# Latent block with gated conv, expert routing, attention, cross-attention, gated FFN

A Trainium2 kernel in Tile, and a series of changes to it. Each change is traced through the code, then its result is given.

The kernel carries a residual of 1024 channels by 256 tokens through a gated convolution, expert routing, a pooling and self-attention mixer, cross-attention and a gated feed-forward. Weights arrive by `nc.sync` DMA, most of them in the five slots of `wr`; ScalarE and VectorE split each projection weight into `hi` and `lo` parts, and TensorE sums three products per chunk in a PSUM bank of `pb` or `pacc`. `Pipe(3)` records the work in a software pipeline: a weight's split begins when its entry is added, its matmuls and its post are recorded when it is popped, and `later` puts work off by a few pops. Tiles of one tag share a fixed number of slots, and a slot passes on once every reader of the earlier tile has finished. The semaphores between engines are generated from the recorded reads and writes.

## The inputs

The reference program's inputs, by name, type and shape:

~~~text
x: float32 [1, 256, 1024]
c: float32 [1, 1024]
ctx: float32 [1, 256, 1024]
c_ctx: float32 [1024]
ada_w: float32 [1, 1024, 6144]
ada_b: float32 [1, 6144]
norm_g: float32 [1, 2, 1024]
sc_w_in: float32 [1, 1024, 3072]
sc_conv: float32 [1, 3, 1024]
sc_w_out: float32 [1, 1024, 1024]
hy_w_in: float32 [0, 1024, 3072]
hy_conv: float32 [0, 3, 3072]
hy_f_w1: float32 [0, 33, 64]
hy_f_b1: float32 [0, 64]
hy_f_w2: float32 [0, 64, 64]
hy_f_b2: float32 [0, 64]
hy_f_w3: float32 [0, 64, 4096]
hy_sin_freq: float32 [0, 64]
hy_skip: float32 [0, 2, 1024]
hy_w_out: float32 [0, 1024, 1024]
at_w_qkv: float32 [0, 1024, 1536]
at_q_g: float32 [0, 128]
at_k_g: float32 [0, 128]
at_w_o: float32 [0, 1024, 1024]
moe_router: float32 [1, 1024, 16]
moe_w_gate: float32 [1, 16, 1024, 1024]
moe_w_up: float32 [1, 16, 1024, 1024]
moe_w_down: float32 [1, 16, 1024, 1024]
mem_2: float32 [1, 256, 1024]
norm_mix_g_2: float32 [1, 1024]
w_in_2: float32 [1, 1024, 2048]
pool_w_2: float32 [1, 4, 128, 128]
pool_scale_2: float32 [1, 512]
q_norm_g_2: float32 [1, 64]
k_norm_g_2: float32 [1, 64]
w_out_2: float32 [1, 1024, 1024]
norm_xattn_g_2: float32 [1, 1024]
norm_mem_g_2: float32 [1, 1024]
w_xq_2: float32 [1, 1024, 1024]
w_xkv_2: float32 [1, 1024, 2048]
xq_norm_g_2: float32 [1, 256]
xk_norm_g_2: float32 [1, 256]
w_xo_2: float32 [1, 1024, 1024]
norm_ffn_g_2: float32 [1, 1024]
w_up_2: float32 [1, 1024, 5632]
conv_w_2: float32 [1, 3, 5632]
conv_b_2: float32 [1, 5632]
w_down_2: float32 [1, 2816, 1024]
~~~

## The kernel

This version passes the check below. Parts that the changes do not touch are left out, as marked.

~~~python
from contextlib import ExitStack
import concourse.bass as bass
import concourse.tile as tile
from concourse import mybir
from concourse._compat import with_exitstack
from concourse.bass import ds, ts
F32 = mybir.dt.float32
F32R = mybir.dt.float32r
BF16 = mybir.dt.bfloat16
AF = mybir.ActivationFunctionType
ALU = mybir.AluOpType
AX = mybir.AxisListType
PSUM = bass.MemoryType.PSUM
P = 128
S = 256
D = 1024
KT = D // P
NE = 16
CAP = 32
DFF = 2816
NF = DFF // P
EPS = 1e-6
POOL_WINDOWS = (2, 4, 8, 16)
VECS = [
# ... lines 25 to 38 left out
VOFF = {}
# ... lines 40 to 43 left out
NVEC = _n
COFF = {"ident": 0, "iota": 128, "cos": 160, "sin": 288, "inv": 416, "mask": 480}
NCONST = 608
class Pipe:
    def __init__(self, lag):
        self.lag = lag
        self.q = []
        self.due = []
    def add(self, prep, pe, post=None):
        got = prep() if prep else None
        self.q.append([pe, post, got])
        if len(self.q) > 1:
            self._ready(self.q[-2])
        while len(self.q) > self.lag:
            self._pop()
    def _ready(self, e):
        if e[2] is not None and e[2][-1] is not None:
            e[2][-1]()
            e[2] = (*e[2][:-1], None)
    def job(self, fn, *a):
        self.add(None, lambda: fn(*a))
    def later(self, n, fn, *a):
        self.due.append([n, fn, a])
    def _pop(self):
# ... lines 68 to 79 left out
        for d in due:
            if d[0] <= 0:
                d[1](*d[2])
    def flush(self):
        while self.q:
            self._pop()
        while self.due:
            due, self.due = self.due, []
            for d in due:
                d[1](*d[2])
# ... lines 90 to 115 left out
):
# ... lines 117 to 119 left out
    cp = ctx.enter_context(tc.tile_pool(name="cp", bufs=1))
    wr = ctx.enter_context(tc.tile_pool(name="wr", bufs=5))
    sp = ctx.enter_context(tc.tile_pool(name="sp", bufs=3))
    pacc = ctx.enter_context(tc.tile_pool(name="pacc", bufs=4, space=PSUM))
    pb = ctx.enter_context(tc.tile_pool(name="pb", bufs=4, space=PSUM))
    sm = ctx.enter_context(tc.tile_pool(name="sm", bufs=2))
    pipe = Pipe(3)
    vec = cp.tile([P, NVEC], F32, name="vec")
    nc.scalar.dma_start(vec, vecs)
    resid = cp.tile([P, KT, S], F32, name="resid")
    nc.sync.dma_start(resid, xT)
    con = cp.tile([P, 480], F32, name="con")
    nc.scalar.dma_start(con, consts[:, 0:480])
    poolw = cp.tile([P, 4, P], F32, name="poolw")
    qkg = cp.tile([P, 4, 64], F32, name="qkg")
    def V(name, i=0, n=1):
        o = VOFF[name] + i
        return vec[:, o : o + n]
    def C(name, n, i=0):
        o = COFF[name] + i
        return con[:, o : o + n]
    gg = cp.tile([P, 2], F32, name="gg")
    nc.gpsimd.tensor_mul(gg, V("xq_norm_g_2", 0, 2), V("xk_norm_g_2", 0, 2))
    ident = C("ident", P)
    ones = cp.tile([P, 1], F32, name="ones")
    nc.gpsimd.memset(ones, 1.0)
    half = cp.tile([P, 16], F32, name="half")
    nc.gpsimd.memset(half, -0.5)
    identb = cp.tile([P, P], BF16, name="identb")
    nc.gpsimd.tensor_copy(identb, ident)
    maskb = cp.tile([P, P], BF16, name="maskb")
    def actA(n):
        return cp.tile([P, 2, KT, S], F32R, tag="actA", name=n)
    def actB(n):
        return cp.tile([P, 2, KT, S], F32R, tag="actB", name=n)
    def f(ap):
        return ap.bitcast(F32)
    uid = [0]
    def nm(s):
        uid[0] += 1
        return f"{s}_{uid[0]}"
    extra = []
    nload = [0]
    def load(src, pieces=1, cols=False):
        nload[0] += 1
        pool = extra[0] if extra and nload[0] % 6 == 0 else wr
        t = pool.tile([P, 4096], F32, tag=f"w_{pool.name}", name=nm("w"))
        t = t.rearrange("p (a b) -> p a b", b=src.shape[2])[:, 0 : src.shape[1]]
        n = src.shape[2 if cols else 1] // pieces
        for i in range(pieces):
            sl = (slice(None), slice(None), ts(i, n)) if cols else (slice(None), ts(i, n))
            nc.sync.dma_start(t[sl], src[sl])
        return t
    def load_cols(w, c0, pieces=1, cols=False):
        return load(w[:, c0 : c0 + 512].rearrange("(k p) n -> p k n", p=P), pieces, cols)
    def load_rows(w, r0, n=512, pieces=1):
        return load(w[r0 : r0 + n, :].rearrange("(k p) n -> p k n", p=P), pieces)
    def split_w(wap):
        a, b = wap.shape[1], wap.shape[2]
        hi = sp.tile([P, a, b], F32R, tag="whi", name=nm("whi"), bufs=4)
        lo = sp.tile([P, a, b], F32R, tag="wlo", name=nm("wlo"))
        nc.scalar.copy(hi, wap)
        return hi, lo, lambda: nc.vector.tensor_sub(lo, wap, f(hi))
    def bank(pool, n="b"):
        return pool.tile([P, 512], F32, tag=pool.name, name=nm(n))
    def products(ps, hi, lo, act, ks, k0, first, last, **kw):
        for part in (ks[:-1], ks[-1:]):
            for k in part:
                mm(ps, hi[:, k], act[:, 0, k0 + k], start=(first and k == ks[0]), stop=False, **kw)
                mm(ps, hi[:, k], act[:, 1, k0 + k], start=False, stop=False, **kw)
            for k in part:
                mm(ps, lo[:, k], act[:, 0, k0 + k], start=False, stop=(last and k == ks[-1]), **kw)
    def proj_chan(w, act, post, pool=None):
        pool = pool or pb
        box = []
        def pe(hi, lo):
            box.append(bank(pool)[:, 0:S])
            products(box[0], hi, lo, act, range(KT), 0, True, True)
        pipe.add(lambda: split_w(w), pe, lambda: post(box[0]))
    def proj_part(w, act, banks, ms, k0, post=None):
        n = w.shape[1]
        out = lambda m: banks[m % 4][:, ts(m // 4, S)]
        def pe(hi, lo):
            for i, m in enumerate(ms):
                products(
                    out(m), hi[:, :, ts(i, P)], lo[:, :, ts(i, P)], act, range(n), k0, k0 == 0 and m < 4, k0 + n == KT, skip_group_check=True
                )
        def fin():
            for m in ms:
                post(m, out(m))
        pipe.add(lambda: split_w(w), pe, fin if post else None)
    def proj_tok(w, act, post, pool=None):
        pool = pool or pb
        pss = []
        def piece(k2):
            def pe(hi, lo):
                if k2 == 0:
                    pss.extend(bank(pool) for _ in range(2))
                for i in range(2):
                    k = 2 * k2 + i
                    for t in range(2):
                        mm(pss[t], act[:, 0, k, ts(t, P)], hi[:, i], start=(k == 0), stop=False)
                        mm(pss[t], act[:, 1, k, ts(t, P)], hi[:, i], start=False, stop=False)
                for i in range(2):
                    k = 2 * k2 + i
                    for t in range(2):
                        mm(pss[t], act[:, 0, k, ts(t, P)], lo[:, i], start=False, stop=(k == KT - 1))
            def fin():
                if k2 == KT // 2 - 1:
                    for t in range(2):
                        post(t, pss[t])
            pipe.add(lambda: split_w(w[:, 2 * k2 : 2 * k2 + 2]), pe, fin)
        return [lambda k2=k2: piece(k2) for k2 in range(KT // 2)]
    def square(src):
        sq = sm.tile([P, S], F32, tag="sq", name=nm("sq"))
        nc.scalar.activation(sq, src, AF.Square)
        return sq
    def add_square(total, src, first):
        if first:
            nc.scalar.activation(total, src, AF.Square)
        else:
            nc.gpsimd.tensor_add(total, total, square(src))
    def sum_sq(ssp, sq, first=True, last=True):
        for t in range(2):
            mm(ssp[:, t : t + 1], sq[:, ts(t, P)], ones, start=(first and t == 0), stop=last, skip_group_check=True)
    def rstd_of(ss, scale, n):
        a = sm.tile([P, n], F32, tag=f"rs_a{n}", name=nm("rsa"))
        nc.vector.tensor_scalar(a, ss, scale, EPS, ALU.mult, ALU.add)
        r = sm.tile([P, n], F32, tag=f"rs_r{n}", name=nm("rsr"))
        nc.gpsimd.tensor_tensor(r, a, half[:, 0:n], ALU.pow)
        return r
    def bcast_cols(ps, r):
        for t in range(2):
            mm(ps[:, ts(t, P)], r[:, t : t + 1].to_broadcast([P, P]), ident, start=True, stop=True)
    def rstd_bcast(r):
        ps = bank(pb)
        bcast_cols(ps[:, 0:S], r)
        rb = sm.tile([P, S], F32, tag="rb", name=nm("rb"), bufs=1)
        nc.vector.tensor_copy(rb, ps[:, 0:S])
        return rb
    def split_act(act, k, src):
        nc.scalar.copy(act[:, 0, k], src)
        nc.vector.tensor_sub(act[:, 1, k], src, f(act[:, 0, k]))
    def split_scaled(act, k, src, col):
        nc.scalar.activation(act[:, 0, k], src, AF.Copy, scale=col)
        def low():
            nc.vector.scalar_tensor_tensor(act[:, 1, k], src, col, f(act[:, 0, k]), ALU.mult, ALU.subtract)
        return low
    mcol = cp.tile([P, 48], F32, name="mcol")
    siluc = cp.tile([P, 8], F32, name="siluc")
# ... lines 270 to 272 left out
    mo = moe.enter_context(tc.tile_pool(name="mo", bufs=1))
    with (
        tc.tile_pool(name="pa", bufs=1) as pa,
        tc.tile_pool(name="pa2", bufs=2) as pa2,
        tc.tile_pool(name="wx", bufs=1) as wx,
    ):
        extra.append(wx)
        def ada_load(g, q, pieces=1):
            return load(ada_w[256 * q : 256 * q + 256, 2048 * g : 2048 * g + 2048].rearrange("(k p) n -> p k n", p=P), pieces)
        ada_ps = {}
        rows = {}
        def ada_piece(g, q, w):
# ... lines 285 to 296 left out
            if q == 3:
                rows[g] = pa2.tile([P, 512], F32, tag="rows", name=nm("rows"), bufs=1)
                nc.vector.tensor_copy(rows[g], ada_ps[g])
        def ada_turn(g):
            tp = bank(pacc, "adat")
            for b in range(4):
                nc.tensor.transpose(tp[:, ts(b, P)], rows[g][:, ts(b, P)], ident)
            nc.vector.tensor_add(
                mcol[:, 16 * g : 16 * g + 16].rearrange("p (j b) -> p j b", b=4),
                tp.rearrange("p (b j r) -> p j b r", b=4, j=4)[:, :, :, 0],
                V("ada_b", 16 * g, 16).rearrange("p (j b) -> p j b", b=4),
            )
        w_ada = [ada_load(0, q, 1 + q // 3) for q in range(4)]
        w_c0 = load_cols(sc_w_in, 1024, pieces=4, cols=True)
        mask = pa.tile([P, P], F32, name="mask")
        rtr = pa.tile([P, KT, NE], F32, name="rtr")
        xn = f(actB("xn")[:, 0])
        tot = pa2.tile([P, S], F32, tag="tot", name="tot0")
# ... lines 315 to 326 left out
        gm = pa.tile([P, 8], F32, name="gm1")
        nc.vector.scalar_tensor_tensor(gm, mcol[:, SC1 : SC1 + 8], 1.0, V("norm_g", 0, 8), ALU.add, ALU.mult)
        h = actA("h")
        def norm1():
            tt = {}
            for k in range(KT + 2):
                if k < KT:
                    nc.scalar.activation(h[:, 0, k], xn[:, k], AF.Identity, scale=gm[:, k : k + 1], bias=mcol[:, SH1 + k : SH1 + k + 1])
                    tt[k] = pa2.tile([P, S], F32, tag="ht", name=nm("ht"), bufs=3)
                    nc.gpsimd.tensor_scalar(tt[k], xn[:, k], gm[:, k : k + 1], mcol[:, SH1 + k : SH1 + k + 1], ALU.mult, ALU.add)
                if k >= 2:
                    nc.vector.tensor_sub(h[:, 1, k - 2], tt[k - 2], f(h[:, 0, k - 2]))
# ... lines 339 to 341 left out
        def post_c(m, ps):
            cs[m] = pa2.tile([P, S], F32, tag="c", name=nm("c"), bufs=4)
            nc.scalar.copy(cs[m], ps)
        pads = [pa.tile([P, S + 2], F32, name=f"pad{i}") for i in range(2)]
# ... lines 346 to 348 left out
        def post_v(m, ps):
            p = pads[m % 2]
            nc.vector.tensor_mul(p[:, 1 : S + 1], cs[m], ps)
            y = pa2.tile([P, S], F32, tag="y", name=nm("y"), bufs=4)
            nc.vector.tensor_scalar_mul(y, p[:, 0:S], V("sc_conv", m))
            for j in range(1, 3):
                nc.vector.scalar_tensor_tensor(y, p[:, j : j + S], V("sc_conv", 8 * j + m), y, ALU.mult, ALU.add)
            ys[m] = y
        def post_b(m, ps):
            if not z:
                z.append(actB("z"))
            zt = pa2.tile([P, S], F32, tag="zt", name=nm("zt"))
            nc.vector.tensor_mul(zt, ys[m], ps)
            split_act(z[0], m, zt)
        gm2 = pa.tile([P, 8], F32, name="gm2")
        rg = pa.tile([P, KT, NE], F32, name="rg")
        lbias = pa.tile([P, NE], F32, name="lbias")
        tot = pa2.tile([P, S], F32, tag="tot", name="tot1")
        psums = {}
        def post_lat(m, ps):
            nc.vector.scalar_tensor_tensor(resid[:, m], ps, mcol[:, G1 + m : G1 + m + 1], resid[:, m], ALU.mult, ALU.add)
            if m < KT - 1:
                add_square(tot, resid[:, m], m == 0)
            else:
                psums["sq"] = square(resid[:, m])
        def lat_logits(m):
            if m == 0:
                psums["lg"] = bank(pacc, "lg")
            for t in range(2):
                mm(
                    psums["lg"][:, ts(t, NE)],
                    resid[:, m, ts(t, P)],
                    rg[:, m],
                    start=(m == 0 and t == 0),
                    stop=(m == KT - 1),
                    skip_group_check=True,
                )
        def router_gain():
            nc.vector.scalar_tensor_tensor(gm2, mcol[:, SC2 : SC2 + 8], 1.0, V("norm_g", 8, 8), ALU.add, ALU.mult)
            nc.vector.tensor_mul(rg, rtr, gm2.rearrange("p (k e) -> p k e", e=1).to_broadcast([P, KT, NE]))
            lb = bank(pacc, "lb")
            for k in range(KT):
                mm(lb[:, 0:NE], mcol[:, SH2 + k : SH2 + k + 1].to_broadcast([P, P]), rtr[:, k], start=(k == 0), stop=(k == KT - 1))
            nc.vector.tensor_copy(lbias, lb[:, 0:NE])
            nc.gpsimd.tensor_copy(maskb, mask)
        def lat_end():
            psums["ss"] = bank(pacc, "ss")
            sum_sq(psums["ss"], tot, True, False)
            sum_sq(psums["ss"], psums["sq"], False, True)
# ... lines 398 to 418 left out
        for m in range(KT):
# ... lines 420 to 424 left out
            if m == 6:
                for i in range(4):
                    pipe.job(lat_logits, i)
        for i in range(4, KT):
            pipe.job(lat_logits, i)
        pipe.job(lat_end)
        pipe.flush()
        extra.clear()
        if dbg: dbg("lat1", resid)
        rc = rstd_of(psums["ss"][:, 0:2], 1.0 / D, 2)
        logit = pa.tile([P, 2, NE], F32, name="logit")
        for t in range(2):
            nc.vector.scalar_tensor_tensor(logit[:, t], psums["lg"][:, ts(t, NE)], rc[:, t : t + 1], lbias, ALU.mult, ALU.add)
        rbp = bank(pb)
        bcast_cols(rbp[:, 0:S], rc)
        mx = pa.tile([P, 2], F32, name="mx")
        nc.vector.reduce_max(mx, logit, axis=AX.X)
        nmx = pa.tile([P, 2], F32, name="nmx")
        nc.vector.tensor_scalar_mul(nmx, mx, -1.0)
        rb = sm.tile([P, S], F32, tag="rb", name=nm("rb"), bufs=1)
        nc.vector.tensor_copy(rb, rbp[:, 0:S])
        ex = pa.tile([P, 2, NE], F32, name="ex")
        sums = pa.tile([P, 2], F32, name="sums")
        for t in range(2):
            nc.scalar.activation(ex[:, t], logit[:, t], AF.Exp, bias=nmx[:, t : t + 1], accum_out=sums[:, t : t + 1])
        rsum = pa.tile([P, 2], F32, name="rsum")
        nc.vector.reciprocal(rsum, sums)
        aff = mo.tile([P, 2, NE], F32, name="aff")
        for t in range(2):
            nc.vector.tensor_scalar_mul(aff[:, t], ex[:, t], rsum[:, t : t + 1])
        at_ps = bank(pb, "at")
        for t in range(2):
            nc.tensor.transpose(at_ps[0:NE, ts(t, P)], aff[:, t], ident)
        cur = pa2.tile([NE, S], F32, tag="cur", name="cur0")
        nc.vector.tensor_copy(cur, at_ps[0:NE, 0:S])
        h2 = f(actB("h2")[:, 0])
        h2t = f(actA("h2t")[:, 0]).rearrange("p k s -> p (k s)").rearrange("p (t c) -> p t c", t=2)
        for k in range(KT):
            t = pa2.tile([P, S], F32, tag="ht", name=nm("ht"), bufs=3)
# ... lines 464 to 471 left out
        for r in range(CAP // 8):
            m8 = pa.tile([NE, 8], F32, name=f"m8_{r}")
            nc.vector.max(m8, cur)
            nxt = pa2.tile([NE, S], F32, tag="cur", name=f"cur{r + 1}")
            nc.vector.match_replace(nxt, m8, cur, -1.0)
            cur = nxt
        sel = pa.tile([NE, S], F32, name="sel")
        nc.vector.tensor_scalar(sel, cur, 0.0, None, ALU.is_lt)
        cs_ = pa.tile([NE, S], F32, name="cs_")
# ... lines 481 to 485 left out
        slot = pa.tile([P, 2, NE], F32, name="slot")
        nc.vector.tensor_copy(slot.rearrange("p t e -> p (t e)"), sl_ps[:, 0 : 2 * NE])
        if dbg: dbg("slot", slot); dbg("aff", aff)
        onehot = [mo.tile([P, 2, 4, CAP], F32, name=f"onehot{i}") for i in range(4)]
# ... lines 490 to 497 left out
    mx = moe.enter_context(tc.tile_pool(name="mx", bufs=1))
    xs = [mx.tile([P, KT, 4 * CAP], F32, name=f"xs{i}") for i in range(4)]
# ... lines 500 to 516 left out
    def mem_norm():
        w = load(memT)
        ssm = bank(pb, "ssm")
        for k in range(KT):
            sum_sq(ssm, square(w[:, k]), k == 0, k == KT - 1)
        mrb = rstd_bcast(rstd_of(ssm[:, 0:2], 1.0 / D, 2))
        m_act.append(actB("m_act"))
        for k in range(KT):
            nc.vector.scalar_tensor_tensor(w[:, k], w[:, k], V("norm_mem_g_2", k), mrb, ALU.mult, ALU.mult)
            split_act(m_act[0], k, w[:, k])
    def mem_keys(q):
        if q == 0:
            kvt[0] = cp.tile([P, 2, KT, S], F32, tag="actA", name="kvt")
        xkT = kvt[0][:, 0]
        w = load_cols(w_xkv, 512 * q)
        def post_xk(m, ps):
            nc.vector.tensor_scalar_mul(xkT[:, m], ps, gg[:, m % 2 : m % 2 + 1])
            sqk[m] = square(ps)
        def norm(head):
            ssk = bank(pb, "ssk")
            for i in range(2):
                sum_sq(ssk, sqk[2 * head + i], i == 0, i == 1)
            r = rstd_of(ssk[:, 0:2], 1.0 / 256, 2)
            bp = bank(pb, "bk")[:, 0:S]
            bcast_cols(bp, r)
            for i in range(2):
                nc.vector.tensor_mul(xkT[:, 2 * head + i], xkT[:, 2 * head + i], bp)
# ... lines 544 to 550 left out
    def mem_values(q):
        xv = kvt[0][:, 1].rearrange("p k s -> p (k s)").rearrange("p (t d) -> p t d", t=2)
        w = load_cols(w_xkv, 1024 + 512 * q)
        for j in proj_tok(w, m_act[0], lambda t, ps: nc.scalar.copy(xv[:, t, ts(q, 512)], ps)):
            j()
        pipe.flush()
    def gathers():
        for q in range(1, 4):
            gather(q)
# ... lines 560 to 565 left out
    with tc.tile_pool(name="pe", bufs=2) as pe:
        acc = [bank(pacc, "acc") for _ in range(4)]
        for e in range(NE):
            q4, e4 = e // 4, e % 4
            stp = bank(pb, "stp")
            rep = pe.tile([P, 2, P], F32, tag="rep", name=nm("rep"))
# ... lines 572 to 593 left out
            st = pe.tile([P, S], F32R, tag="st", name=nm("st"))
            nc.vector.tensor_copy(st, stp[:, 0:S])
            gcol = pe.tile([P, 1], F32, tag="gcol", name=nm("gcol"))
            nc.vector.tensor_copy(gcol, stp[:, S : S + 1])
            sil = pe.tile([P, 256], F32, tag="sil", name=nm("sil"))
            nc.scalar.activation(sil, gu[:, 0], AF.Silu)
            hid = pe.tile([P, 256], F32, tag="hid", name=nm("hid"))
# ... lines 601 to 604 left out
            hT = pe.tile([P, 256], F32, tag="hT", name=nm("hT"))
# ... lines 606 to 619 left out
            y = [pe.tile([P, 256], F32R, tag=f"y{i}", name=nm("y")) for i in range(2)]
# ... lines 621 to 639 left out
    tp_ = tl.enter_context(tc.tile_pool(name="tp", bufs=1))
    def actC(n):
        return tp_.tile([P, 2, KT, S], F32R, tag="actC", name=n)
    rcb = {}
    totals = {}
    def finish_latent(key, act, gain):
        totals[key] = tp_.tile([P, S], F32, tag="tot", name=f"tot_{key}")
        low = []
        def post(m, ps):
            if key == "mix":
                nc.vector.scalar_tensor_tensor(resid[:, m], ps, mcol[:, G2 + m : G2 + m + 1], resid[:, m], ALU.mult, ALU.add)
            else:
                nc.vector.tensor_add(resid[:, m], ps, resid[:, m])
            low.append(split_scaled(act, m, resid[:, m], V(gain, m)))
            if m:
                low.pop(0)()
            add_square(totals[key], resid[:, m], m == 0)
            if m == KT - 1:
                low.pop(0)()
        return post
    def latent_rstd(key):
        ssp = bank(pb, "ss")
        sum_sq(ssp, totals[key])
        rcb[key] = rstd_of(ssp[:, 0:2], 1.0 / D, 2)
    with tc.tile_pool(name="mi", bufs=1) as px, tc.tile_pool(name="mi2", bufs=2) as px2:
        cosg = px.tile([P, 2, 2, 64], F32, name="cosg")
        sing = px.tile([P, 2, 2, 64], F32, name="sing")
# ... lines 667 to 669 left out
        qT = px.tile([P, 4, S], F32, name="qT")
        kT = px.tile([P, 4, S], F32, name="kT")
        vt = px.tile([P, 2, 512], F32, name="vt")
        wk = load_cols(w_in, 1024, pieces=4)
        wq, wv, wu = (load_cols(w_in, c) for c in (512, 1536, 0))
        def hd(ap):
            return ap.rearrange("p (h d) -> p h d", d=64)
        def big(n):
            return px2.tile([P, 512], F32, tag="big", name=nm(n), bufs=5)
        xg = actB("xg")
        post_moe = finish_latent("mix", xg, "norm_mix_g_2")
        def lat2(m):
            post_moe(m, acc[m // 2][:, ts(m % 2, 256)])
        def rstd_mix_b():
            rcb["b"] = rstd_bcast(rcb["mix"])
        turned = {}
        def post_qk(which, t, ps):
            raw = big("raw")
            nc.scalar.activation(raw, ps, AF.Copy, scale=rcb["mix"][:, t : t + 1])
            t1 = big("t1")
            nc.scalar.activation(t1, raw, AF.Square)
            ss = px2.tile([P, 8], F32, tag="ss8", name=nm("ss8"))
            cb = cosg[:, t, which].rearrange("p (h d) -> p h d", h=1)
            sb = sing[:, t, which].rearrange("p (h d) -> p h d", h=1)
            box = []
            def norm():
                nc.vector.reduce_sum(ss, hd(t1), axis=AX.X)
                box.append(rstd_of(ss, 1.0 / 64, 8))
            def rope():
                nc.vector.tensor_mul(hd(raw), hd(raw), box[0].rearrange("p (h d) -> p h d", d=1).to_broadcast([P, 8, 64]))
                t2 = big("t2")
                nc.gpsimd.tensor_mul(hd(t2)[:, :, 0:32], hd(raw)[:, :, 32:64], sb[:, :, 0:32].to_broadcast([P, 8, 32]))
                nc.gpsimd.tensor_mul(hd(t2)[:, :, 32:64], hd(raw)[:, :, 0:32], sb[:, :, 32:64].to_broadcast([P, 8, 32]))
                nc.vector.tensor_mul(hd(t1), hd(raw), cb.to_broadcast([P, 8, 64]))
                box.append(t2)
            def fin():
                nc.vector.tensor_add(t1, t1, box[1])
                turned[which, t] = t1
            pipe.later(1, norm)
            pipe.later(2, rope)
            pipe.later(3, fin)
        def turn_qk(which, t):
            tp = bank(pb, "qkT")
            for i in range(4):
                nc.tensor.transpose(tp[:, ts(i, P)], turned[which, t][:, ts(i, P)], ident)
            nc.scalar.copy((kT if which else qT)[:, :, ts(t, P)], tp.rearrange("p (i n) -> p i n", i=4))
        kj = proj_tok(wk, xg, lambda t, ps: post_qk(1, t, ps))
        qj = proj_tok(wq, xg, lambda t, ps: post_qk(0, t, ps), pool=pacc)
        vj = proj_tok(wv, xg, lambda t, ps: nc.scalar.activation(vt[:, t], ps, AF.Copy, scale=rcb["mix"][:, t : t + 1]), pool=pacc)
        pooled = {}
        def post_u(g, ps):
            win = POOL_WINDOWS[g]
            u = px2.tile([P, 16 + S], F32, tag="u", name=nm("u"), bufs=1)
            nc.gpsimd.memset(u[:, 0:16], 0.0)
            nc.vector.tensor_mul(u[:, 16:], ps, rcb["b"])
            s = u
            step = 1
            while step < win:
                n = px2.tile([P, 16 + S], F32, tag="win", name=nm("win"))
                nc.gpsimd.memset(n[:, 0:16], 0.0)
                nc.gpsimd.tensor_add(n[:, 16:], s[:, 16:], s[:, 16 - step : 16 - step + S])
                s = n
                step *= 2
            pl = px2.tile([P, S], F32, tag="pl", name=nm("pl"), bufs=3)
            nc.gpsimd.tensor_mul(pl[:, 0:16], s[:, 16:32], C("inv", 16, 16 * g))
            nc.gpsimd.tensor_sub(pl[:, 0:16], pl[:, 0:16], u[:, 16:32])
            def fin():
                nc.vector.scalar_tensor_tensor(pl[:, 16:], s[:, 32:], 1.0 / win, u[:, 32:], ALU.mult, ALU.subtract)
                pooled[g] = pl
            pipe.later(1, fin)
        cat = actC("cat")
        def pool_mix(g):
            ps = bank(pb, "pool")[:, 0:S]
            mm(ps, poolw[:, g], pooled[g], start=True, stop=True)
            pipe.later(1, split_scaled(cat, g, ps, V("pool_scale_2", g)))
        st_ = {}
        def scores(hp):
            sps = [bank(pacc, "s") for _ in range(2)]
            for t in range(2):
                for i in range(2):
                    o = sps[i][:, P * t : P * t + P * (t + 1)]
                    mm(o, qT[ts(i, 64), hp, ts(t, P)], kT[ts(i, 64), hp, 0 : P * (t + 1)], start=True, stop=False, skip_group_check=True)
                for i in range(2):
                    mm(sps[i][:, 2 * P * t : 2 * P * t + P], identb, maskb, start=False, stop=True, skip_group_check=True)
            mxs = px2.tile([P, 4], F32, tag="mxs", name=nm("mxs"))
            for i in range(2):
                nc.vector.reduce_max(mxs[:, 2 * i : 2 * i + 1], sps[i][:, 0:P], axis=AX.X)
                nc.vector.reduce_max(mxs[:, 2 * i + 1 : 2 * i + 2], sps[i][:, P : 3 * P], axis=AX.X)
            nc.vector.tensor_scalar_mul(mxs, mxs, -0.125)
            pr = [big("pr") for i in range(2)]
            sums = px2.tile([P, 4], F32, tag="sums", name=nm("sums"))
            for i in range(2):
                for t in range(2):
                    c = slice(2 * i + t, 2 * i + t + 1)
                    sl = slice(P * t, P * t + P * (t + 1))
                    nc.scalar.activation(pr[i][:, sl], sps[i][:, sl], AF.Exp, bias=mxs[:, c], scale=0.125, accum_out=sums[:, c])
            st_[hp] = pr, sums
        def diag(hp):
            pr, sums = st_[hp]
            nc.vector.reciprocal(sums, sums)
            dg = px2.tile([P, 4, P], F32, tag="dg", name=nm("dg"), bufs=1)
            for c in range(4):
                nc.vector.tensor_scalar_mul(dg[:, c], ident, sums[:, c : c + 1])
            st_[hp] = pr, dg
        def turn_p(hp):
            pr, dg = st_[hp]
            st_[hp] = []
            for i in range(2):
                tp = bank(pb, "pT")
                for b in range(3):
                    mm(tp[:, ts(b, P)], pr[i][:, ts(b, P)], dg[:, 2 * i + (b > 0)], start=True, stop=True)
                pT = big("pT")
                if i:
                    nc.scalar.copy(pT[:, 0 : 3 * P], tp[:, 0 : 3 * P])
                else:
                    nc.vector.tensor_copy(pT[:, 0 : 3 * P], tp[:, 0 : 3 * P])
                st_[hp].append(pT)
        def weigh(hp):
            o_ps = bank(pb, "o")
            for i in range(2):
                h0 = 128 * hp + 64 * i
                mm(o_ps[ts(i, 64), 0:S], vt[:, 0, h0 : h0 + 64], st_[hp][i][:, 0:S], start=True, stop=False, skip_group_check=True)
            for i in range(2):
                h0 = 128 * hp + 64 * i
                mm(o_ps[ts(i, 64), P:S], vt[:, 1, h0 : h0 + 64], st_[hp][i][:, S : S + P], start=False, stop=True, skip_group_check=True)
            split_act(cat, 4 + hp, o_ps[:, 0:S])
        def uj(g):
            proj_chan(wu[:, :, ts(g, P)], xg, lambda ps: post_u(g, ps))
        job = pipe.job
        kj[0]()
        for m in range(4):
            lat2(m)
        kj[1]()
        for m in range(4, 8):
            lat2(m)
        kj[2]()
        job(latent_rstd, "mix")
        kj[3]()
        if dbg: dbg("lat2", resid)
        qj[0]()
        qj[1]()
# ... lines 811 to 820 left out
        vj[3]()
        job(scores, 0)
        uj(3)
        job(scores, 1)
        uj(2)
        job(diag, 0)
        uj(1)
        job(turn_p, 0)
        job(diag, 1)
        job(scores, 2)
        job(weigh, 0)
        uj(0)
        job(turn_p, 1)
        job(pool_mix, 3)
        job(diag, 2)
        job(scores, 3)
        job(pool_mix, 2)
        job(weigh, 1)
        xg2 = actB("xg2")
        post_wo = finish_latent("x", xg2, "norm_xattn_g_2")
        w_o = [load_cols(w_out, 512 * q) for q in range(2)]
        wo_acc = [bank(pacc, "woa") for _ in range(4)]
        def wo(m, k0):
            proj_part(w_o[m // 4][:, k0 : k0 + 4, ts(m % 4, P)], cat, wo_acc, [m], k0, post_wo if k0 else None)
        job(pool_mix, 1)
        job(turn_p, 2)
        job(diag, 3)
        job(pool_mix, 0)
        job(weigh, 2)
        wo(0, 0)
        wo(1, 0)
        job(turn_p, 3)
        wo(2, 0)
        wo(3, 0)
        job(weigh, 3)
        wo(4, 0)
        wo(5, 0)
        wo(6, 0)
        wo(7, 0)
        wo(0, 4)
        wo(1, 4)
        wo(2, 4)
    with tc.tile_pool(name="cx", bufs=1) as px, tc.tile_pool(name="cx2", bufs=2) as px2:
        for m in range(3, KT):
            wo(m, 4)
        if dbg: pipe.flush(); dbg("lat3", resid)
        rc2 = px.tile([P, 2], F32, name="rc2")
        xqT = px.tile([P, KT, S], F32, name="xqT")
        scq = px.tile([P, 4, 2], F32, name="scq")
        def rstd_x():
            latent_rstd("x")
            nc.vector.tensor_mul(rc2, rcb["x"], rcb["x"])
        def post_xq(m, ps):
            nc.vector.tensor_copy(xqT[:, m], ps)
            if m % 2 == 0:
                sqk[m // 2] = px2.tile([P, S], F32, tag="sqk", name=nm("sqk"))
            add_square(sqk[m // 2], ps, m % 2 == 0)
        def xq_sums(head):
            ssq = bank(pb, "ssq")
            sum_sq(ssq, sqk[head])
            t = px2.tile([P, 2], F32, tag="t2", name=nm("t2"))
            nc.vector.tensor_mul(t, ssq[:, 0:2], rc2)
            r = rstd_of(t, 1.0 / 256, 2)
            pipe.later(1, lambda: nc.vector.scalar_tensor_tensor(scq[:, head], r, 1.0 / 16, rcb["x"], ALU.mult, ALU.mult))
        def xscores(head):
            sps = bank(pb, "xs").rearrange("p (t n) -> p t n", t=2)
            for t in range(2):
                for i in range(2):
                    mm(sps[:, t], xqT[:, 2 * head + i, ts(t, P)], xkT[:, 2 * head + i], start=(i == 0), stop=(i == 1))
            mxs = px2.tile([P, 2], F32, tag="mxs", name=nm("mxs"))
            nc.vector.reduce_max(mxs, sps, axis=AX.X)
            nc.vector.scalar_tensor_tensor(mxs, mxs, -1.0, scq[:, head], ALU.mult, ALU.mult)
            pr = px2.tile([P, 2, S], F32, tag="pr", name=nm("pr"))
            sums = px2.tile([P, 2], F32, tag="sums", name=nm("sums"))
            for t in range(2):
                c = slice(t, t + 1)
                nc.scalar.activation(pr[:, t], sps[:, t], AF.Exp, bias=mxs[:, c], scale=scq[:, head, c], accum_out=sums[:, c])
            def norm():
                nc.vector.reciprocal(sums, sums)
                dg = px2.tile([P, 2, P], F32, tag="dg", name=nm("dg"))
                for t in range(2):
                    nc.vector.tensor_scalar_mul(dg[:, t], ident, sums[:, t : t + 1])
                st_[head] = pr, dg
            pipe.later(1, norm)
        def xturn(head):
            pr, dg = st_[head]
            tp = bank(pb, "xpT")
            for b in range(2):
                for t in range(2):
                    mm(tp[:, b * S + t * P : b * S + t * P + P], pr[:, t, ts(b, P)], dg[:, t], start=True, stop=True)
            pT = px2.tile([P, 2, S], F32, tag="pT", name=nm("pT"))
            nc.scalar.copy(pT.rearrange("p b s -> p (b s)"), tp)
            st_[head] = pT
        def xweigh(head):
            for i in range(2):
                o_ps = bank(pb, "xo")[:, 0:S]
                for b in range(2):
                    mm(o_ps, xv[:, b, 256 * head + P * i : 256 * head + P * i + P], st_[head][:, b], start=(b == 0), stop=(b == 1))
                split_act(oact, 2 * head + i, o_ps)
        oact = actC("oact")
        w_q = [load_cols(w_xq, 512 * q) for q in range(2)]
        def xq(m):
            proj_chan(w_q[m // 4][:, :, ts(m % 4, P)], xg2, lambda ps: post_xq(m, ps))
        xq(0)
        xq(1)
        job(rstd_x)
        xq(2)
        job(xq_sums, 0)
        xq(3)
        job(xscores, 0)
        xq(4)
        job(xq_sums, 1)
        xq(5)
        job(xturn, 0)
        job(xscores, 1)
        xq(6)
        job(xq_sums, 2)
        job(xweigh, 0)
        xq(7)
        job(xturn, 1)
        job(xscores, 2)
        w_o2 = [load_cols(w_xo, 512 * q) for q in range(2)]
        xo_acc = [bank(pacc, "xoa") for _ in range(4)]
        xg3 = actB("xg3")
        post_xo = finish_latent("f", xg3, "norm_ffn_g_2")
        def xo(m):
            proj_part(w_o2[m // 4][:, 0:4, ts(m % 4, P)], oact, xo_acc, [m], 0)
        def xo4(q, k0):
            proj_part(w_o2[q][:, k0 : k0 + 2], oact, xo_acc, range(4 * q, 4 * q + 4), k0, post_xo if k0 == 6 else None)
        job(xweigh, 1)
        job(xq_sums, 3)
        xo(0)
        xo(1)
        job(xscores, 3)
        job(xturn, 2)
        xo(2)
        xo(3)
        xo(4)
        job(xweigh, 2)
        job(xturn, 3)
        xo(5)
        xo(6)
        xo(7)
        job(xweigh, 3)
        xo4(0, 4)
        xo4(1, 4)
        xo4(0, 6)
    with tc.tile_pool(name="fp", bufs=2) as fp:
        xo4(1, 6)
        if dbg: pipe.flush(); dbg("lat4", resid)
        acc = None
        cvs = {}
        hds = {}
        def rstd_f_b():
            rcb["fb"] = rstd_bcast(rcb["f"])
        def post_up(fi, a, ps):
            if a == 0:
                cvs[fi] = fp.tile([P, 2, S], F32, tag="cv", name=nm("cv"), bufs=3)
            cv = cvs[fi]
            ch = a * NF + fi
            u = fp.tile([P, S], F32, tag="u", name=nm("u"), bufs=3)
            nc.vector.tensor_mul(u, ps, rcb["fb"])
            nc.scalar.activation(cv[:, a], u, AF.Identity, scale=V("conv_w_2", 88 + ch), bias=V("conv_b_2", ch))
            def taps():
                nc.vector.scalar_tensor_tensor(cv[:, a, 1:S], u[:, 0 : S - 1], V("conv_w_2", 44 + ch), cv[:, a, 1:S], ALU.mult, ALU.add)
                nc.vector.scalar_tensor_tensor(cv[:, a, 2:S], u[:, 0 : S - 2], V("conv_w_2", ch), cv[:, a, 2:S], ALU.mult, ALU.add)
                if a == 0:
                    nc.scalar.activation(cv[:, 0], cv[:, 0], AF.Silu)
                else:
                    nc.vector.tensor_mul(cv[:, 0], cv[:, 0], cv[:, 1])
                    hds[fi] = fp.tile([P, 2, 1, S], F32R, tag="hd", name=nm("hd"), bufs=4)
                    split_act(hds[fi], 0, cv[:, 0])
            pipe.later(1, taps)
        def down_pe(fi, hi, lo):
            h_ = hds[fi]
            for m in range(8):
                o = acc[m // 2][:, ts(m % 2, 256)]
                mm(o, hi[:, m], h_[:, 0, 0], start=(fi == 0 and m % 2 == 0), stop=False, skip_group_check=True)
                mm(o, hi[:, m], h_[:, 1, 0], start=False, stop=False, skip_group_check=True)
                mm(o, lo[:, m], h_[:, 0, 0], start=False, stop=(fi == NF - 1), skip_group_check=True)
        wds = {}
        def down(fi):
            if fi % 4 == 0:
                wds[fi // 4] = load_rows(w_down, P * fi, min(512, DFF - P * fi))
            pipe.add(
                lambda: split_w(wds[fi // 4][:, fi % 4].rearrange("p (m n) -> p m n", m=8)),
                lambda hi, lo: down_pe(fi, hi, lo),
            )
        for fi in range(NF):
            if fi % 2 == 0:
                t = wr.tile([P, 4096], F32, tag="w_wr", name=nm("w"))
                wt = t.rearrange("p (k n) -> p k n", k=KT)
                for a in range(2):
                    nc.sync.dma_start(
                        wt[:, :, ts(a, 256)],
                        w_up[:, a * DFF + P * fi : a * DFF + P * fi + 256].rearrange("(k p) n -> p k n", p=P),
                    )
            for a in range(2):
                c0 = a * 256 + (fi % 2) * P
                def post(ps, fi=fi, a=a):
                    if fi:
                        post_up(fi, a, ps)
                    else:
                        pipe.later(3 - 2 * a, post_up, fi, a, ps)
                proj_chan(wt[:, :, c0 : c0 + P], xg3, post)
                if fi == 0:
                    job((latent_rstd, rstd_f_b)[a], *(("f",) if a == 0 else ()))
            if fi == 1:
                acc = [bank(pacc, "facc") for _ in range(4)]
            if fi >= 2:
                down(fi - 2)
        down(NF - 2)
        down(NF - 1)
        pipe.flush()
        for m in range(KT):
            o = fp.tile([P, S], F32, tag="o", name=nm("o"), bufs=8)
            nc.vector.tensor_add(o, acc[m // 2][:, ts(m % 2, 256)], resid[:, m])
            (nc.sync if m % 2 else nc.scalar).dma_start(outT[ts(m, P), :], o)
def _constants():
    import numpy as np
    con = np.zeros((P, NCONST), np.float32)
    con[:, 0:128] = np.eye(P, dtype=np.float32)
    q, k = np.arange(P)[:, None], np.arange(P)[None, :]
    con[:, 480:608] = np.where(k <= q, 0.0, -1e30)
    con[:, 128:160] = np.arange(1, CAP + 1, dtype=np.float32)
    inv = np.float32(10000.0) ** (-np.arange(32, dtype=np.float32) / np.float32(32))
    ang = np.arange(S, dtype=np.float32)[:, None] * inv[None, :]
    cos, sin = np.cos(ang), np.sin(ang)
    for t in range(2):
# ... lines 1050 to 1084 left out
def kernel(**inputs):
# ... lines 1086 to 1090 left out
    args = [
        nc.dram_tensor(f"in_{n}", v.shape, mybir.dt.from_np(v.dtype), kind="ExternalInput").ap() for n, v in arrays.items()
    ]
    out = nc.dram_tensor("outT", (D, S), F32, kind="ExternalOutput").ap()
# ... lines 1095 to 1099 left out
~~~

## The check

Each version is built for the chip and then run in the instruction-level simulator with its race detector on. The run must end, and the outputs must be finite and agree with the reference within bounds. A version can fail by a data race (a PSUM bank conflict among them), a semaphore race, a deadlock, NaN or inf, wrong values, a read of memory that it has not written, or a refusal by the build. The simulator fills memory that was never written with NaN and refuses most reads of bytes that still belong to an earlier tile. Tile gives a tile its slot at its first write; tiles of one tag take their slots in the order in which the code first writes them, while other ready work may be reordered; a deadlock over slots is found when the kernel is built.

## Change 1, to the kernel above

~~~diff
--- before.py
+++ after.py
@@ -182,20 +182,31 @@
         return hi, lo, lambda: nc.vector.tensor_sub(lo, wap, f(hi))
     def bank(pool, n="b"):
         return pool.tile([P, 512], F32, tag=pool.name, name=nm(n))
-    def products(ps, hi, lo, act, ks, k0, first, last, **kw):
-        for part in (ks[:-1], ks[-1:]):
+    def products(ps, hi, lo, act, ks, k0, first, last, parts=(0, 1), **kw):
+        for i in parts:
+            part = (ks[:-1], ks[-1:])[i]
             for k in part:
                 mm(ps, hi[:, k], act[:, 0, k0 + k], start=(first and k == ks[0]), stop=False, **kw)
                 mm(ps, hi[:, k], act[:, 1, k0 + k], start=False, stop=False, **kw)
             for k in part:
                 mm(ps, lo[:, k], act[:, 0, k0 + k], start=False, stop=(last and k == ks[-1]), **kw)
-    def proj_chan(w, act, post, pool=None):
-        pool = pool or pb
-        box = []
+    held = []
+    def proj_chan(w, act, post, hold=False):
         def pe(hi, lo):
-            box.append(bank(pool)[:, 0:S])
-            products(box[0], hi, lo, act, range(KT), 0, True, True)
-        pipe.add(lambda: split_w(w), pe, lambda: post(box[0]))
+            ps = bank(pb)[:, 0:S]
+            args = ps, hi, lo, act, range(KT), 0, True, True
+            products(*args, parts=(0,))
+            held.append((args, post))
+        def fin():
+            while not hold and held:
+                held.pop(0)()
+        def pe_all(hi, lo):
+            pe(hi, lo)
+            if not hold:
+                for i, (args, p) in enumerate(held):
+                    products(*args, parts=(1,))
+                    held[i] = lambda p=p, ps=args[0]: p(ps)
+        pipe.add(lambda: split_w(w), pe_all, fin)
     def proj_part(w, act, banks, ms, k0, post=None):
         n = w.shape[1]
         out = lambda m: banks[m % 4][:, ts(m // 4, S)]
@@ -713,13 +724,13 @@
             for i in range(4):
                 nc.tensor.transpose(tp[:, ts(i, P)], turned[which, t][:, ts(i, P)], ident)
             nc.scalar.copy((kT if which else qT)[:, :, ts(t, P)], tp.rearrange("p (i n) -> p i n", i=4))
-        kj = proj_tok(wk, xg, lambda t, ps: post_qk(1, t, ps))
+        kj = proj_tok(wk, xg, lambda t, ps: pipe.later(1, post_qk, 1, t, ps))
         qj = proj_tok(wq, xg, lambda t, ps: post_qk(0, t, ps), pool=pacc)
         vj = proj_tok(wv, xg, lambda t, ps: nc.scalar.activation(vt[:, t], ps, AF.Copy, scale=rcb["mix"][:, t : t + 1]), pool=pacc)
         pooled = {}
         def post_u(g, ps):
             win = POOL_WINDOWS[g]
-            u = px2.tile([P, 16 + S], F32, tag="u", name=nm("u"), bufs=1)
+            u = px2.tile([P, 16 + S], F32, tag="u", name=nm("u"), bufs=4)
             nc.gpsimd.memset(u[:, 0:16], 0.0)
             nc.vector.tensor_mul(u[:, 16:], ps, rcb["b"])
             s = u
@@ -730,13 +741,10 @@
                 nc.gpsimd.tensor_add(n[:, 16:], s[:, 16:], s[:, 16 - step : 16 - step + S])
                 s = n
                 step *= 2
-            pl = px2.tile([P, S], F32, tag="pl", name=nm("pl"), bufs=3)
-            nc.gpsimd.tensor_mul(pl[:, 0:16], s[:, 16:32], C("inv", 16, 16 * g))
-            nc.gpsimd.tensor_sub(pl[:, 0:16], pl[:, 0:16], u[:, 16:32])
-            def fin():
-                nc.vector.scalar_tensor_tensor(pl[:, 16:], s[:, 32:], 1.0 / win, u[:, 32:], ALU.mult, ALU.subtract)
-                pooled[g] = pl
-            pipe.later(1, fin)
+            nc.gpsimd.tensor_mul(s[:, 16:32], s[:, 16:32], C("inv", 16, 16 * g))
+            nc.gpsimd.tensor_scalar(s[:, 32:], s[:, 32:], 1.0 / win, None, ALU.mult)
+            nc.gpsimd.tensor_sub(u[:, 16:], s[:, 16:], u[:, 16:])
+            pooled[g] = u[:, 16:]
         cat = actC("cat")
         def pool_mix(g):
             ps = bank(pb, "pool")[:, 0:S]
@@ -796,15 +804,11 @@
         def uj(g):
             proj_chan(wu[:, :, ts(g, P)], xg, lambda ps: post_u(g, ps))
         job = pipe.job
-        kj[0]()
-        for m in range(4):
-            lat2(m)
-        kj[1]()
-        for m in range(4, 8):
-            lat2(m)
-        kj[2]()
+        for k2 in range(4):
+            kj[k2]()
+            lat2(2 * k2)
+            lat2(2 * k2 + 1)
         job(latent_rstd, "mix")
-        kj[3]()
         if dbg: dbg("lat2", resid)
         qj[0]()
         qj[1]()
@@ -920,7 +924,7 @@
         oact = actC("oact")
         w_q = [load_cols(w_xq, 512 * q) for q in range(2)]
         def xq(m):
-            proj_chan(w_q[m // 4][:, :, ts(m % 4, P)], xg2, lambda ps: post_xq(m, ps))
+            proj_chan(w_q[m // 4][:, :, ts(m % 4, P)], xg2, lambda ps: post_xq(m, ps), hold=m == 0)
         xq(0)
         xq(1)
         job(rstd_x)
@@ -947,18 +951,18 @@
             proj_part(w_o2[m // 4][:, 0:4, ts(m % 4, P)], oact, xo_acc, [m], 0)
         def xo4(q, k0):
             proj_part(w_o2[q][:, k0 : k0 + 2], oact, xo_acc, range(4 * q, 4 * q + 4), k0, post_xo if k0 == 6 else None)
+        xo(0)
         job(xweigh, 1)
         job(xq_sums, 3)
-        xo(0)
         xo(1)
+        xo(2)
         job(xscores, 3)
         job(xturn, 2)
-        xo(2)
         xo(3)
         xo(4)
         job(xweigh, 2)
+        xo(5)
         job(xturn, 3)
-        xo(5)
         xo(6)
         xo(7)
         job(xweigh, 3)
@@ -1018,19 +1022,22 @@
             for a in range(2):
                 c0 = a * 256 + (fi % 2) * P
                 def post(ps, fi=fi, a=a):
-                    if fi:
+                    n = {(0, 0): 3, (0, 1): 3, (1, 0): 1}.get((fi, a))
+                    if n:
+                        pipe.later(n, post_up, fi, a, ps)
+                    else:
                         post_up(fi, a, ps)
-                    else:
-                        pipe.later(3 - 2 * a, post_up, fi, a, ps)
-                proj_chan(wt[:, :, c0 : c0 + P], xg3, post)
-                if fi == 0:
-                    job((latent_rstd, rstd_f_b)[a], *(("f",) if a == 0 else ()))
+                proj_chan(wt[:, :, c0 : c0 + P], xg3, post, hold=fi == 0 and a == 0)
+                if fi == 0 and a:
+                    job(latent_rstd, "f")
+                if fi == 1 and a == 0:
+                    job(rstd_f_b)
             if fi == 1:
                 acc = [bank(pacc, "facc") for _ in range(4)]
-            if fi >= 2:
-                down(fi - 2)
-        down(NF - 2)
-        down(NF - 1)
+            if fi >= 3:
+                down(fi - 3)
+        for fi in range(NF - 3, NF):
+            down(fi)
         pipe.flush()
         for m in range(KT):
             o = fp.tile([P, S], F32, tag="o", name=nm("o"), bufs=8)
~~~

The change holds back the last-chunk matmuls of a first projection until the next one, keeps the pooled result in `u` with four slots, and reorders the `kj`, `lat2`, `xo`, `down` and rstd jobs. Two things are to be checked: whether the `whi`, `wlo` and bank tiles kept in `held` stay valid until their `parts=(1,)` matmuls, and whether every `oact` chunk that `xo(0)` reads is written first.

With `Pipe(3)`, one further weight is split before the held `parts=(1,)` are issued: three `whi` and three `wlo` tiles are live against four and three slots, and two banks against four. They stay valid. `xo(0)` reads `oact` chunks 0 to 3, yet `xweigh(1)`, writer of 2 and 3, is queued behind it. This second fault, a read of unwritten bytes, waits for the simulator; slots are settled earlier, at the build.

The table `{(0, 0): 3, (0, 1): 3, (1, 0): 1}` makes three `post_up` calls due in the pop of `job(rstd_f_b)`. They fill `bufs=3` of `u` in `fp`, and each leaves reads of its tile to `pipe.later(1, taps)`.

The next entry, `fi` 1 with `a` 1, calls `post_up` from its post, before the loop over `due` that ends `_pop`. Its `nc.vector.tensor_mul(u, ps, rcb["fb"])` needs a fourth slot, and all the `taps` stand behind it in written order on VectorE. The write waits for the taps, the taps for the write.

Verdict: it deadlocks.

Result: the version deadlocked.

~~~text
DeadlockException: Deadlock detected!
Tile u_941_6582 (needed by I-6583, InstTensorTensor from kernel.py::986) is waiting for a slot of tag 'u' of pool 'fp' (bufs=3); all of that tag's slots are held by u_934_6543, u_935_6546, u_937_6550.
Tile w_1006_7095 (needed by I-7096, InstDMACopy from kernel.py::1018) is waiting for a slot of tag 'w_wr' of pool 'wr' (bufs=5); all of that tag's slots are held by w_1002_7059, w_925_6501, w_949_6636, w_954_6673, w_980_6886.
If the tiles on a line above must be live at the same time, raise bufs= for their tag or give some of them another tag.
  line 1102, in kernel: with tile.TileContext(nc) as tc:
~~~

## Change 2, to the kernel above

~~~diff
--- before.py
+++ after.py
@@ -254,7 +254,7 @@
     def rstd_bcast(r):
         ps = bank(pb)
         bcast_cols(ps[:, 0:S], r)
-        rb = sm.tile([P, S], F32, tag="rb", name=nm("rb"), bufs=1)
+        rb = sm.tile([P, S], F32, tag="rb", name=nm("rb"))
         nc.vector.tensor_copy(rb, ps[:, 0:S])
         return rb
     def split_act(act, k, src):
@@ -441,7 +441,7 @@
         nc.vector.reduce_max(mx, logit, axis=AX.X)
         nmx = pa.tile([P, 2], F32, name="nmx")
         nc.vector.tensor_scalar_mul(nmx, mx, -1.0)
-        rb = sm.tile([P, S], F32, tag="rb", name=nm("rb"), bufs=1)
+        rb = sm.tile([P, S], F32, tag="rb", name=nm("rb"))
         nc.vector.tensor_copy(rb, rbp[:, 0:S])
         ex = pa.tile([P, 2, NE], F32, name="ex")
         sums = pa.tile([P, 2], F32, name="sums")
@@ -730,7 +730,7 @@
                 nc.gpsimd.tensor_add(n[:, 16:], s[:, 16:], s[:, 16 - step : 16 - step + S])
                 s = n
                 step *= 2
-            pl = px2.tile([P, S], F32, tag="pl", name=nm("pl"), bufs=3)
+            pl = px2.tile([P, S], F32, tag="pl", name=nm("pl"))
             nc.gpsimd.tensor_mul(pl[:, 0:16], s[:, 16:32], C("inv", 16, 16 * g))
             nc.gpsimd.tensor_sub(pl[:, 0:16], pl[:, 0:16], u[:, 16:32])
             def fin():
@@ -763,14 +763,13 @@
                     c = slice(2 * i + t, 2 * i + t + 1)
                     sl = slice(P * t, P * t + P * (t + 1))
                     nc.scalar.activation(pr[i][:, sl], sps[i][:, sl], AF.Exp, bias=mxs[:, c], scale=0.125, accum_out=sums[:, c])
-            st_[hp] = pr, sums
-        def diag(hp):
-            pr, sums = st_[hp]
-            nc.vector.reciprocal(sums, sums)
-            dg = px2.tile([P, 4, P], F32, tag="dg", name=nm("dg"), bufs=1)
-            for c in range(4):
-                nc.vector.tensor_scalar_mul(dg[:, c], ident, sums[:, c : c + 1])
-            st_[hp] = pr, dg
+            def norm():
+                nc.vector.reciprocal(sums, sums)
+                dg = px2.tile([P, 4, P], F32, tag="dg", name=nm("dg"), bufs=1)
+                for c in range(4):
+                    nc.gpsimd.tensor_scalar(dg[:, c], ident, sums[:, c : c + 1], None, ALU.mult)
+                st_[hp] = pr, dg
+            pipe.later(1, norm)
         def turn_p(hp):
             pr, dg = st_[hp]
             st_[hp] = []
@@ -823,46 +822,33 @@
         uj(3)
         job(scores, 1)
         uj(2)
-        job(diag, 0)
+        job(turn_p, 0)
+        job(scores, 2)
         uj(1)
-        job(turn_p, 0)
-        job(diag, 1)
-        job(scores, 2)
+        job(pool_mix, 3)
         job(weigh, 0)
+        job(turn_p, 1)
+        job(scores, 3)
         uj(0)
-        job(turn_p, 1)
-        job(pool_mix, 3)
-        job(diag, 2)
-        job(scores, 3)
+        job(weigh, 1)
+        job(turn_p, 2)
         job(pool_mix, 2)
-        job(weigh, 1)
+        job(weigh, 2)
+        job(pool_mix, 1)
         xg2 = actB("xg2")
         post_wo = finish_latent("x", xg2, "norm_xattn_g_2")
         w_o = [load_cols(w_out, 512 * q) for q in range(2)]
-        wo_acc = [bank(pacc, "woa") for _ in range(4)]
-        def wo(m, k0):
-            proj_part(w_o[m // 4][:, k0 : k0 + 4, ts(m % 4, P)], cat, wo_acc, [m], k0, post_wo if k0 else None)
-        job(pool_mix, 1)
-        job(turn_p, 2)
-        job(diag, 3)
+        w_o_ = [w_o[m // 4][:, :, ts(m % 4, P)] for m in range(KT)]
+        job(turn_p, 3)
         job(pool_mix, 0)
-        job(weigh, 2)
-        wo(0, 0)
-        wo(1, 0)
-        job(turn_p, 3)
-        wo(2, 0)
-        wo(3, 0)
         job(weigh, 3)
-        wo(4, 0)
-        wo(5, 0)
-        wo(6, 0)
-        wo(7, 0)
-        wo(0, 4)
-        wo(1, 4)
-        wo(2, 4)
+        if dbg: pipe.flush(); dbg("cat", f(cat[:, 0]))
+        proj_chan(w_o_[0], cat, lambda ps: post_wo(0, ps))
+        proj_chan(w_o_[1], cat, lambda ps: post_wo(1, ps))
+        proj_chan(w_o_[2], cat, lambda ps: post_wo(2, ps))
     with tc.tile_pool(name="cx", bufs=1) as px, tc.tile_pool(name="cx2", bufs=2) as px2:
         for m in range(3, KT):
-            wo(m, 4)
+            proj_chan(w_o_[m], cat, lambda ps, m=m: post_wo(m, ps))
         if dbg: pipe.flush(); dbg("lat3", resid)
         rc2 = px.tile([P, 2], F32, name="rc2")
         xqT = px.tile([P, KT, S], F32, name="xqT")
@@ -899,7 +885,7 @@
                 nc.vector.reciprocal(sums, sums)
                 dg = px2.tile([P, 2, P], F32, tag="dg", name=nm("dg"))
                 for t in range(2):
-                    nc.vector.tensor_scalar_mul(dg[:, t], ident, sums[:, t : t + 1])
+                    nc.gpsimd.tensor_scalar(dg[:, t], ident, sums[:, t : t + 1], None, ALU.mult)
                 st_[head] = pr, dg
             pipe.later(1, norm)
         def xturn(head):
~~~

The change defers `diag` as `norm` within `scores`, moves both `dg` scalings to `nc.gpsimd`, resizes `rb` and `pl`, reorders the attention jobs, and uses `proj_chan` for the output projection. Two things are to be checked: whether each `dg` is complete before `turn_p` or `xturn` reads it, and whether the two `pl` slots and one `dg` slot can be granted in written order without a circular wait.

`pipe.later(1, norm)` falls due no more than one entry after `scores` or `xscores`, and the matching `turn_p` or `xturn` is at least four entries after. Each `dg` write is recorded ahead of its matmuls, so a generated semaphore orders GpSimd before TensorE.

The tightest grant is the `dg` of `scores(2)`, which needs `turn_p(1)` to finish with the one slot. `uj(1)`, `pool_mix(3)`, `weigh(0)` and `turn_p(1)` take five banks against four in `pb`. The waiting write stands on `nc.gpsimd`, not on VectorE. The bank of `uj(1)` is emptied by `nc.vector.tensor_mul(u[:, 16:], ps, rcb["b"])`, which shares no column with the GpSimd memset of `u[:, 0:16]`, so VectorE runs it and a bank returns.

`pl` for `uj(1)` takes the slot that `pool_mix(3)` reads, and `uj(0)` the one that `pool_mix(2)` reads. GpSimd's part of both tiles was recorded ahead of that `dg`, and `turn_p(2)`, which precedes `pool_mix(2)`, reads the third `dg`, not the fourth. No wait returns to itself.

Verdict: it passes the check.

Result: the version passed the check.

## Change 3, to the kernel above

~~~diff
--- before.py
+++ after.py
@@ -182,8 +182,9 @@
         return hi, lo, lambda: nc.vector.tensor_sub(lo, wap, f(hi))
     def bank(pool, n="b"):
         return pool.tile([P, 512], F32, tag=pool.name, name=nm(n))
-    def products(ps, hi, lo, act, ks, k0, first, last, **kw):
-        for part in (ks[:-1], ks[-1:]):
+    def products(ps, hi, lo, act, ks, k0, first, last, parts=(0, 1), **kw):
+        for i in parts:
+            part = (ks[:-1], ks[-1:])[i]
             for k in part:
                 mm(ps, hi[:, k], act[:, 0, k0 + k], start=(first and k == ks[0]), stop=False, **kw)
                 mm(ps, hi[:, k], act[:, 1, k0 + k], start=False, stop=False, **kw)
@@ -730,13 +731,10 @@
                 nc.gpsimd.tensor_add(n[:, 16:], s[:, 16:], s[:, 16 - step : 16 - step + S])
                 s = n
                 step *= 2
-            pl = px2.tile([P, S], F32, tag="pl", name=nm("pl"), bufs=3)
-            nc.gpsimd.tensor_mul(pl[:, 0:16], s[:, 16:32], C("inv", 16, 16 * g))
-            nc.gpsimd.tensor_sub(pl[:, 0:16], pl[:, 0:16], u[:, 16:32])
-            def fin():
-                nc.vector.scalar_tensor_tensor(pl[:, 16:], s[:, 32:], 1.0 / win, u[:, 32:], ALU.mult, ALU.subtract)
-                pooled[g] = pl
-            pipe.later(1, fin)
+            nc.gpsimd.tensor_mul(s[:, 16:32], s[:, 16:32], C("inv", 16, 16 * g))
+            nc.gpsimd.tensor_scalar(s[:, 32:], s[:, 32:], 1.0 / win, None, ALU.mult)
+            nc.gpsimd.tensor_sub(u[:, 16:], s[:, 16:], u[:, 16:])
+            pooled[g] = u[:, 16:]
         cat = actC("cat")
         def pool_mix(g):
             ps = bank(pb, "pool")[:, 0:S]
@@ -955,10 +953,10 @@
         job(xturn, 2)
         xo(2)
         xo(3)
+        job(xweigh, 2)
         xo(4)
-        job(xweigh, 2)
+        xo(5)
         job(xturn, 3)
-        xo(5)
         xo(6)
         xo(7)
         job(xweigh, 3)
~~~

The change adds a `parts` argument to `products`, computes the pooled result in place in `s` and `u` on `nc.gpsimd` instead of in `pl`, and moves `xweigh` and `xturn` jobs among the `xo` calls. Two things are to be checked: whether the single `u` slot and the `pb` banks can be handed on while `pool_mix` is pending, and whether `xweigh(2)` finds its `st_` entry ready.

`post_u(3)` fills the only `u` slot (`bufs=1`) and now ends with `pooled[g] = u[:, 16:]`, so the slot's last reader is the matmul in `pool_mix(3)`. The queue runs `uj(3)`, `scores(1)`, `uj(2)`, `diag(0)`, `uj(1)`, `turn_p(0)`, and reaches `pool_mix(3)` only after `turn_p(1)`.

`post_u(2)` asks for a second tile. Its `nc.vector.tensor_mul(u[:, 16:], ps, rcb["b"])` cannot start, and the `pb` bank it reads stays held. The Trainium skill (PSUM — Partial Sum Buffer) makes VectorE a strict FIFO and starts matmuls in program order. In written order `diag(0)`, which writes `dg` on `nc.vector`, stands behind that multiply; `turn_p(0)` needs this `dg`; and `pool_mix(3)` stands behind `turn_p(0)` on TensorE. One slot is held, one more is wanted, and the only release lies behind the request.

`xturn(2)` stores `st_[head] = pT` three entries before `job(xweigh, 2)`, so that entry is ready. The build still ends on the circle over `u`.

Verdict: it deadlocks.

Result: the version deadlocked.

~~~text
DeadlockException: Deadlock detected!
Tile u_683_5101 (needed by I-5102, InstMemset from kernel.py::724) is waiting for a slot of tag 'u' of pool 'mi2' (bufs=1); all of that tag's slots are held by u_669_5031.
Tile w_842_5999 (needed by I-6000, InstDMACopy from kernel.py::171) is waiting for a slot of tag 'w_wr' of pool 'wr' (bufs=5); all of that tag's slots are held by w_587_4624, w_715_5269, w_716_5271, w_778_5621, w_779_5623.
If the tiles on a line above must be live at the same time, raise bufs= for their tag or give some of them another tag.
  line 1093, in kernel: with tile.TileContext(nc) as tc:
~~~
